# A change to a kernel

A Trainium2 kernel in Tile. Each change is traced through the code before it is run; then its result is given, and at the end why.

## The inputs

From the reference program:

~~~python
D_MODEL = 2048
BATCH = 1
SEQ = 256
DEPTH = 2
EPS = 1e-6
GDN_HEADS = 8
GDN_DK = 128
GDN_DV = 128
GDN_QK = GDN_HEADS * GDN_DK
GDN_V = GDN_HEADS * GDN_DV
GDN_CONV = 4
GDN_CHUNK = 64
M2_HEADS = 16
M2_HEADDIM = 64
M2_DINNER = M2_HEADS * M2_HEADDIM
M2_GROUPS = 2
M2_DSTATE = 128
M2_CONV = 4
M2_CHUNK = 256
HG_HEADS = 8
HG_DK = 128
HG_DV = 128
HG_QK = HG_HEADS * HG_DK
HG_V = HG_HEADS * HG_DV
HG_CHUNK = 32
MB_HEADS = 8
MB_DH = 128
MB_WIDTH = MB_HEADS * MB_DH
MB_BLOCK = 256
MB_TOPK = 3
MB_QBLOCK = 16
ROPE_THETA = 500000.0
ROPE_DIM = MB_DH // 4
MEM_LEN = 256
XA_HEADS = 4
XA_DH = 128
XA_WIDTH = XA_HEADS * XA_DH
D_FF = 5632
FFN_CONV = 3
AB_IN = 2 * GDN_QK + 2 * GDN_V + 2 * GDN_HEADS + 2 * M2_DINNER + 2 * M2_GROUPS * M2_DSTATE + M2_HEADS
AB_OUT = GDN_V + M2_DINNER
CD_IN = 2 * HG_QK + 2 * HG_V + 3 * MB_WIDTH
CD_OUT = HG_V + MB_WIDTH
kernel_name = "hybrid_gdn_ssd_hgrn2_moba_block"
F32 = jnp.float32
~~~

The reference program's inputs, by name, type and shape:

~~~text
x: float32 [1, 256, 2048]
mem: float32 [1, 256, 2048]
positions: int32 [1, 256]
norm_mix: float32 [2, 2048]
norm_mem: float32 [2, 2048]
norm_ffn: float32 [2, 2048]
mem_norm: float32 [2048]
xa_wq: float32 [2, 2048, 512]
xa_wk: float32 [2, 2048, 512]
xa_wv: float32 [2, 2048, 512]
xa_wo: float32 [2, 512, 2048]
xa_qnorm: float32 [2, 128]
xa_knorm: float32 [2, 128]
ffn_w_in: float32 [2, 2048, 11264]
ffn_conv_w: float32 [2, 3, 11264]
ffn_conv_b: float32 [2, 11264]
ffn_w_out: float32 [2, 5632, 2048]
ab_w_in: float32 [1, 2048, 6688]
ab_w_out: float32 [1, 2048, 2048]
gdn_conv_w: float32 [1, 4, 3072]
gdn_a_log: float32 [1, 8]
gdn_dt_bias: float32 [1, 8]
gdn_norm: float32 [1, 128]
m2_conv_w: float32 [1, 4, 1536]
m2_conv_b: float32 [1, 1536]
m2_dt_bias: float32 [1, 16]
m2_a_log: float32 [1, 16]
m2_d: float32 [1, 16]
m2_norm: float32 [1, 1024]
cd_w_in: float32 [1, 2048, 7168]
cd_w_out: float32 [1, 2048, 2048]
hgrn_lb: float32 [2, 1024]
hgrn_norm: float32 [1, 128]
moba_qnorm: float32 [1, 128]
moba_knorm: float32 [1, 128]
~~~

## The kernel

This version passes the check below. Parts that the changes do not touch are left out, as marked.

~~~python
import math
from contextlib import ExitStack
import numpy as np
import concourse.bass as bass
import concourse.tile as tile
from concourse import mybir
from concourse.masks import make_identity
F32 = mybir.dt.float32
F32R = mybir.dt.float32r
I32 = mybir.dt.int32
U32 = mybir.dt.uint32
AF = mybir.ActivationFunctionType
ALU = mybir.AluOpType
AX = mybir.AxisListType
PSUM = bass.MemoryType.PSUM
DRAM = bass.MemoryType.DRAM
EPS = 1e-6
NEG = -1e30
P = 128
T = 256
KD = 16
PAR = {}
# ... lines 23 to 33 left out
NPAR = _n
def _col(a):
    a = np.asarray(a)
    return np.ascontiguousarray(a.reshape(-1, P).T)
def _feat(w, cols):
    k = w.shape[0] // P
    return np.stack([w[:, c:c + P].reshape(k, P, P).transpose(1, 0, 2).reshape(P, k * P) for c in cols])
def _tok(w, c0, n):
    w = w[:, c0:c0 + 512 * n].reshape(4, 4, P, n, 512)
    return w.transpose(3, 0, 2, 1, 4).reshape(4 * n, P, 2048)
def _outp(w, kh):
    k = w.shape[0] // P
    m = 16 // kh
    w = w.reshape(k // kh, kh, P, 16 // m, m, P)
    return w.transpose(0, 3, 2, 4, 1, 5).reshape(-1, P, 2048)
# ... lines 49 to 55 left out
    def put(name, cols):
        par[:, PAR[name]:PAR[name] + cols.shape[1]] = cols
# ... lines 58 to 87 left out
    small = np.concatenate([ab[:, 4096:4112], ab[:, 6672:6688]], axis=1)
# ... lines 89 to 103 left out
ALL = ("mix0", "xa0", "ffn0", "mix1", "xa1", "ffn1")
def build(tc, A, phases=ALL):
    AHEAD = 200
    nc = tc.nc
    V, S, G, PE = nc.vector, nc.scalar, nc.gpsimd, nc.tensor
    ctx = ExitStack()
    cst = ctx.enter_context(tc.tile_pool(name="cst", bufs=1))
    rawp = ctx.enter_context(tc.tile_pool(name="rawp", bufs=5))
    hlp = ctx.enter_context(tc.tile_pool(name="hlp", bufs=3))
    wk = ctx.enter_context(tc.tile_pool(name="wk", bufs=3))
    sm = ctx.enter_context(tc.tile_pool(name="sm", bufs=2))
    psa = ctx.enter_context(tc.tile_pool(name="psa", bufs=3, space=PSUM))
    pss = ctx.enter_context(tc.tile_pool(name="pss", bufs=5, space=PSUM))
    dr = ctx.enter_context(tc.tile_pool(name="dr", bufs=1, space=DRAM))
    tp, NT, NH, NC = None, 0, 0, 0
    def t1(name, dt=F32, shape=(P, T)):
        if shape[1] == P:
            return tp.tile(list(shape), dt, name=name, tag="h", bufs=NH)
        return tp.tile(list(shape), dt, name=name, tag="t", bufs=NT)
    def tc1(name):
        return tp.tile([P, T], F32, name=name, tag="c", bufs=NC)
    def acc():
        return psa.tile([P, 512], F32, name="acc", tag="acc")
    def sps():
        return pss.tile([P, 512], F32, name="sps", tag="sps")
    chains = []
    now = 0
    def chain(gen, delay=0):
        chains.append([now + delay, gen])
    def tick():
        nonlocal now
        now += 1
        for c in list(chains):
            if c[0] <= now:
                d = next(c[1], None)
                if d is None:
                    chains.remove(c)
                else:
                    c[0] = now + d
    def until(cond):
        n = 0
        while not cond():
            tick()
            n += 1
            assert n < 10000 and (chains or cond())
    def drain():
        until(lambda: not chains)
    hT = cst.tile([P, KD, T], F32, name="hT")
    par = cst.tile([P, NPAR], F32, name="par")
# ... lines 153 to 155 left out
    xx = cst.tile([P, KD, 2, T], F32R, name="xx")
    xh, xl = xx[:, :, 0], xx[:, :, 1]
    mkT = [cst.tile([P, T], F32, name="mkT%d" % h) for h in range(4)]
    mvt = [cst.tile([P, 512], F32, name="mvt%d" % t) for t in range(2)]
    mrt = cst.tile([P, 2], F32, name="mrt")
    ident = cst.tile([P, P], F32, name="ident")
    make_identity(nc, ident)
    identr = cst.tile([32, 32], F32R, name="identr")
    V.tensor_copy(identr, ident[:32, :32])
    ones = cst.tile([P, P], F32, name="ones")
    G.memset(ones, 1.0)
    epst = cst.tile([P, 4], F32, name="epst")
# ... lines 168 to 171 left out
    eps1, eps128, halfpi = epst[:, 0:1], epst[:, 1:2], epst[:, 2:3]
    tri = cst.tile([P, P], F32, name="tri")
    G.affine_select(tri, ones, pattern=[[1, P]], compare_op=ALU.is_ge, fill=0.0, base=0, channel_multiplier=-1)
    def pc(name, j):
        o = PAR[name] + j
        return par[:, o:o + 1]
    def half(t):
        return slice(t * P, (t + 1) * P)
    def stream(ap, n=2048):
        with tc.high_priority(offset=AHEAD):
            return stream_(ap, n)
    def stream_(ap, n):
        out = []
        for s in range(0, n, 1024):
            m = min(1024, n - s)
            raw = rawp.tile([P, 1024], F32, name="raw")
            nc.sync.dma_start(raw[:, :m], ap[:, s:s + m])
            hi = hlp.tile([P, 1024], F32R, name="whi")
            lo = hlp.tile([P, 1024], F32R, name="wlo")
            split(raw[:, :m], hi[:, :m], lo[:, :m])
            out.append((hi, lo))
        return out
    def split(src, h, l):
        S.copy(h, src)
        V.tensor_sub(l, src, h.bitcast(F32))
    def wblk(hl, i):
        hi, lo = hl[i // 8]
        c = (i % 8) * P
        return hi[:, c:c + P], lo[:, c:c + P]
    def mm_feat(ps, hl, src, w0=0, K=KD):
        for k in range(K):
# ... lines 203 to 205 left out
            if isinstance(x, tuple):
                PE.matmul(ps[:, :T], lhsT=hi, rhs=x[0], start=a, stop=False)
                PE.matmul(ps[:, :T], lhsT=hi, rhs=x[1], start=False, stop=False)
                PE.matmul(ps[:, :T], lhsT=lo, rhs=x[0], start=False, stop=z)
            else:
                if z:
                    PE.matmul(ps[:, :T], lhsT=lo, rhs=x[:, 0], start=False, stop=False)
                PE.matmul(ps, lhsT=hi, rhs=x.rearrange("p a t -> p (a t)"), start=a, stop=z)
                if not z:
                    PE.matmul(ps[:, :T], lhsT=lo, rhs=x[:, 0], start=False, stop=False)
            if k % 4 == 3 or z:
                tick()
    def hsrc(k):
        return xh[:, k], xl[:, k]
    def hwide(k):
        return xx[:, k]
    def feat(ap, src=hsrc):
        ps = acc()
        mm_feat(ps, stream(ap), src)
        return ps if src is hwide else ps[:, :T]
    def evac(x, ps, rb):
        S.copy(x, ps[:, T:])
        V.tensor_add(x, x, ps[:, :T])
        V.tensor_mul(x, x, rb)
    def tok(aps, src):
        ps = [acc(), acc()]
        for c in range(4):
            hl = stream(aps[c])
            for kk in range(4):
# ... lines 235 to 239 left out
                for t in range(2):
                    PE.matmul(ps[t], lhsT=h[:, half(t)], rhs=hi, start=k == 0, stop=False)
                    PE.matmul(ps[t], lhsT=l[:, half(t)], rhs=hi, start=False, stop=False)
                    PE.matmul(ps[t], lhsT=h[:, half(t)], rhs=lo, start=False, stop=k == KD - 1)
                tick()
        return ps
    class Norm:
        def __init__(self, g, token=False):
            self.g, self.token = g, token
            self.ss = sm.tile([P, T], F32, name="ss")
        def scaled(self, k, x=None, h=None, l=None):
            x = hT[:, k] if x is None else x
            h, l = (xh, xl) if h is None else (h, l)
            g = par[:, self.g + k:self.g + k + 1]
            S.activation(h[:, k], x, AF.Copy, scale=g)
            V.scalar_tensor_tensor(l[:, k], x, g, h[:, k].bitcast(F32), op0=ALU.mult, op1=ALU.subtract)
        def square(self, k, x=None):
            x = hT[:, k] if x is None else x
            if k == 0:
                S.activation(self.ss, x, AF.Square)
            else:
                sq = wk.tile([P, T], F32, name="sq")
                S.activation(sq, x, AF.Square)
                V.tensor_add(self.ss, self.ss, sq)
        def step(self, k, x=None):
            self.scaled(k, x)
            self.square(k, x)
        def token_scale(self, rt):
            ps = sps()
            for t in range(2):
                PE.matmul(ps[:, t:t + 1], lhsT=self.ss[:, half(t)], rhs=ones[:, 0:1], start=True, stop=True)
            S.activation(rt, ps[:, :2], AF.Sqrt, scale=1.0 / 2048, bias=eps1)
            V.reciprocal(rt, rt)
        def finish(self):
            self.rb = sm.tile([P, T], F32, name="rb")
            self.rt = sm.tile([P, 2], F32, name="rt")
            chain(self.fin(), 2)
        def fin(self):
            yield 0
            ps = sps()[:, :T]
            PE.matmul(ps, lhsT=ones, rhs=self.ss, start=True, stop=True)
            S.activation(self.rb, ps, AF.Sqrt, scale=1.0 / 2048, bias=eps1)
            V.reciprocal(self.rb, self.rb)
            if self.token:
                self.token_scale(self.rt)
    def rowcol(ps, col):
        PE.transpose(ps, col.to_broadcast([P, P]), ident)
    def rows_of(cols, n):
        ps = sps()
        for t in range(2):
            PE.transpose(ps[:n, half(t)], cols[:, t], ident)
        rh, rl = (tp.tile([32, T], F32R, name="row", tag="row", bufs=4) for _ in range(2))
        split(ps[:n, :T], rh[:n], rl[:n])
        return rh, rl
    def bcast(ps, rows, n, c):
        sel = identr[:n, c:c + 1].to_broadcast([n, P])
        PE.matmul(ps, lhsT=sel, rhs=rows[0][:n], start=True, stop=False)
        PE.matmul(ps, lhsT=sel, rhs=rows[1][:n], start=False, stop=True)
    def out_proj(chunk, nh, K, src, nxt=None):
        per = 16 // nh
        for c in range(nh):
            hl = stream(chunk(c), K * per * P)
            for j in range(per):
# ... lines 303 to 306 left out
                if not isinstance(src(0), tuple):
                    V.tensor_add(hT[:, d], hT[:, d], ps[:, T:])
                if nxt is not None:
                    nxt(d)
    def rstd(dst, ss, n):
        S.activation(dst, ss, AF.Sqrt, scale=1.0 / n, bias=eps1)
        V.reciprocal(dst, dst)
    def mem_split(nm, h=None, l=None):
        for c in range(4):
            raw = rawp.tile([P, 4, T], F32, name="raw")
            nc.sync.dma_start(raw, A["memT"][:, 4 * c:4 * c + 4])
            for k in range(4):
                if h is None:
                    nm.step(4 * c + k, raw[:, k])
                else:
                    nm.scaled(4 * c + k, raw[:, k], h, l)
                if k % 2:
                    yield 1
    def head_norm(x, eps_ap):
        ss = sm.tile([P, 4], F32, name="mss")
        for h in range(4):
            sq = wk.tile([P, P], F32, name="msq")
            S.activation(sq, x[:, h], AF.Square, accum_out=ss[:, h:h + 1])
        r = sm.tile([P, 4], F32, name="mr")
        S.activation(r, ss, AF.Sqrt, scale=1.0 / 128, bias=eps_ap)
        V.reciprocal(r, r)
        return r
    def mem_keys(l):
        nm = Norm(PAR["mem_norm"])
        chain(mem_split(nm))
        yield
        until(lambda: not chains)
        kp = tok([A["xa_kv"][l, c] for c in range(4)], hsrc)
        nm.token_scale(mrt)
        gq = sm.tile([P, 1], F32, name="gq")
        V.tensor_mul(gq, pc("xa_qn", l), pc("xa_kn", l))
        kn = []
        for t in range(2):
            x = tp.tile([P, 4, P], F32, name="xk", tag="xk", bufs=2)
            S.activation(x.rearrange("p h d -> p (h d)"), kp[t], AF.Copy, scale=mrt[:, t:t + 1])
            r = head_norm(x, eps1)
            V.tensor_mul(x, x, r[:, :, None].to_broadcast([P, 4, P]))
            kn.append(x)
        def finish():
            for h in range(4):
                ps = sps()[:, :T]
                for t in range(2):
                    PE.transpose(ps[:, half(t)], kn[t][:, h], ident)
                S.activation(mkT[h], ps, AF.Copy, scale=gq)
                yield 1
        chain(finish(), 4)
    def mix_ab(nrm, nxt):
        nonlocal tp, NT, NH, NC
        NT, NH, NC = 37, 12, 12
        with tc.tile_pool(name="tpa", bufs=1) as tp_:
            tp = tp_
            mix_ab_(nrm, nxt)
    def mix_ab_(nrm, nxt):
        rb, rt = nrm.rb, nrm.rt
        win = A["ab_in"]
        ci = 0
        def proj():
            nonlocal ci
            ci += 1
            return feat(win[ci - 1])
        def conv(ps, w, b, name):
            x = wk.tile([P, T], F32, name="cx")
            V.tensor_mul(x, ps, rb)
            y = wk.tile([P, T], F32, name="cy")
            if b is None:
                S.activation(y, x, AF.Copy, scale=w(3))
            else:
                S.activation(y, x, AF.Identity, scale=w(3), bias=b)
            z = wk.tile([P, T], F32, name="cz", bufs=2)
            G.tensor_scalar(z, x, w(0), None, op0=ALU.mult)
            for s in (1, 2):
                V.scalar_tensor_tensor(y[:, s:], x[:, :T - s], w(3 - s), y[:, s:], op0=ALU.mult, op1=ALU.add)
            G.tensor_add(y[:, 3:], y[:, 3:], z[:, :T - 3])
            o = t1(name)
            S.activation(o, y, AF.Silu)
            return o
        def gate(name):
            ps = proj()
            x = wk.tile([P, T], F32, name="cx")
            V.tensor_mul(x, ps, rb)
            o = t1(name)
            S.activation(o, x, AF.Silu)
            return o
        def small(name, n=24):
            return tp.tile([P, 2, n], F32, name=name)
        tri64 = t1("tri64", shape=(P, P))
        blk64 = t1("blk64", shape=(P, P))
        add64 = t1("add64", shape=(P, P))
        addt = t1("addt", shape=(P, P))
        V.tensor_copy(tri64, tri)
        V.memset(tri64[0:64, 64:128], 0.0)
        V.memset(blk64, 0.0)
        V.memset(blk64[0:64, 0:64], 1.0)
        V.memset(blk64[64:128, 64:128], 1.0)
        V.tensor_scalar(add64, tri64, -NEG, NEG, op0=ALU.mult, op1=ALU.add)
        V.tensor_scalar(addt, tri, -NEG, NEG, op0=ALU.mult, op1=ALU.add)
        bad, e, beta, ge, rec = small("bad", 32), small("e", 32), small("beta", 8), small("ge", 8), small("rec", 8)
        s, s2, sp, ag, cum = small("s"), small("s2"), small("sp"), small("ag"), small("cum", 32)
        ea = tp.tile([P, 24], F32, name="ea")
        sdec = tp.tile([P, 4, 8], F32, name="sdec")
        egc, kdc = small("egc", 8), small("kdc", 8)
        gc, acs = cum[:, :, 0:8], cum[:, :, 16:32]
        dt = sp[:, :, 8:24]
        have = {"sc": False, "T": False}
        arow = None
        def scalars():
            raw = rawp.tile([P, 1024], F32, name="raw")
            nc.sync.dma_start(raw[:, :512], A["ab_s"])
            hi = hlp.tile([P, 1024], F32R, name="whi")
            lo = hlp.tile([P, 1024], F32R, name="wlo")
# ... lines 422 to 439 left out
            dtb = par[:, PAR["dtb"]:PAR["dtb"] + 24]
            V.tensor_add(bad[:, :, 8:], bad[:, :, 8:], dtb[:, None, :].to_broadcast([P, 2, 24]))
            V.tensor_scalar(e, bad, -1.0, None, op0=ALU.mult)
            V.tensor_tensor(e, e, bad, op=ALU.min)
            S.activation(e, e, AF.Exp)
            S.activation(ea, par[:, PAR["alog"]:PAR["alog"] + 24], AF.Exp)
            yield 1
            V.tensor_scalar(rec, e[:, :, :8], 1.0, None, op0=ALU.add)
            V.reciprocal(rec, rec)
            V.tensor_scalar(ge, bad[:, :, :8], 0.0, None, op0=ALU.is_ge)
            V.tensor_scalar(beta, e[:, :, :8], -1.0, 1.0, op0=ALU.mult, op1=ALU.add)
            V.tensor_mul(beta, beta, ge)
            V.tensor_add(beta, beta, e[:, :, :8])
            V.tensor_mul(beta, beta, rec)
            yield 1
            e2 = e[:, :, 8:]
            V.tensor_scalar(s, e2, 2.0, None, op0=ALU.add)
            V.reciprocal(s, s)
            V.tensor_mul(s, s, e2)
# ... lines 459 to 461 left out
            for c in (13, 11, 9, 7, 5, 3):
                V.scalar_tensor_tensor(sp, sp, 1.0 / c, s2, op0=ALU.add, op1=ALU.mult)
            V.scalar_tensor_tensor(sp, sp, 1.0, s, op0=ALU.add, op1=ALU.mult)
            V.tensor_scalar(s2, bad[:, :, 8:], 0.0, None, op0=ALU.max)
            V.scalar_tensor_tensor(sp, sp, 2.0, s2, op0=ALU.mult, op1=ALU.add)
            V.scalar_tensor_tensor(ag, sp, -1.0, ea[:, None, :].to_broadcast([P, 2, 24]), op0=ALU.mult, op1=ALU.mult)
            yield 2
            ps = sps()
            pcm = ps[:, 0:64].rearrange("p (t c) -> p t c", t=2)
            for t in range(2):
# ... lines 472 to 474 left out
                if t:
                    PE.matmul(pcm[:, t, 16:32], lhsT=ones, rhs=ag[:, 0, 8:24], start=False, stop=True)
            pg = ps[:, 64:96].rearrange("p (c h) -> p c h", c=4)
            for c in range(4):
                o = 64 * (c % 2)
                PE.matmul(pg[:, c], lhsT=blk64[:, o:o + 1].to_broadcast([P, P]), rhs=ag[:, c // 2, 0:8],
                          start=True, stop=True)
            yield 1
            V.tensor_copy(cum, pcm)
            S.activation(sdec, pg, AF.Exp)
            S.activation(egc, gc, AF.Exp)
            V.tensor_sub(kdc, cum[:, :, 8:16], gc)
            S.activation(kdc, kdc, AF.Exp)
            have["sc"] = True
        qT, kT, kt, AT = [], [], [None] * 8, [None] * 8
        rqk = small("rqk", 16)
        rk = rqk[:, :, 8:16]
        rke = small("rke", 8)
        rc = [tp.tile([P, 2, 4, 4], F32, name="rc%d" % g) for g in range(2)]
        Ld, LO = ([tp.tile([P, 8, 32], F32, name=n, tag=n, bufs=2) for _ in range(2)] for n in ("Ld", "LO"))
        nposted = [0, 0]
        npair = [0, 0]
        def qk_post(h):
            x, y = qT[h], kT[h]
            sq = wk.tile([P, T], F32, name="sq")
            S.activation(sq, x, AF.Square)
            yield 3
            g = h // 4
            ps = sps()
            for t in range(2):
                PE.matmul(ps[:, T + t:T + t + 1], lhsT=sq[:, half(t)], rhs=ones[:, 0:1], start=True, stop=True)
            for t in range(2):
                PE.transpose(ps[:, half(t)], y[:, half(t)], ident)
            kt[h] = t1("ktok")
            S.copy(kt[h], ps[:, :T])
            V.tensor_copy(rqk[:, :, h], ps[:, T:T + 2])
            for t in range(2):
                ks = wk.tile([P, P], F32, name="msq")
                S.activation(ks, kt[h][:, half(t)], AF.Square, accum_out=rqk[:, t, 8 + h:9 + h])
            nposted[g] += 1
        def group(g):
            while nposted[g] < 4 or not have["sc"]:
                yield 1
            hs = slice(4 * g, 4 * g + 4)
            v = rqk.rearrange("p t (j c) -> p t j c", j=2)
            S.activation(v[:, :, 0, hs], v[:, :, 0, hs], AF.Sqrt, scale=128.0, bias=eps128)
            S.activation(v[:, :, 1, hs], v[:, :, 1, hs], AF.Sqrt, bias=eps1)
            for j in range(2):
                V.reciprocal(v[:, :, j, hs], v[:, :, j, hs])
            R = rc[g]
            V.tensor_mul(R[:, :, 0], v[:, :, 1, hs], beta[:, :, hs])
            V.tensor_copy(R[:, :, 1], v[:, :, 0, hs])
            V.tensor_copy(R[:, :, 2], gc[:, :, hs])
            V.tensor_mul(R[:, :, 3], v[:, :, 0, hs], egc[:, :, hs])
            V.tensor_mul(rke[:, :, hs], v[:, :, 1, hs], egc[:, :, hs])
            V.tensor_mul(kdc[:, :, hs], kdc[:, :, hs], v[:, :, 1, hs])
            yield 3
            rows = rows_of(R.rearrange("p t a b -> p t (a b)"), 16)
            yield 2
            for h in range(4 * g, 4 * g + 4):
                chain(pair(h, rows))
                yield 2
        def pair(h, rows):
            hh = h % 4
            p1, p2 = sps(), sps()
            bcast(p1[:, :T], rows, 16, hh)
            bcast(p1[:, T:], rows, 16, 4 + hh)
            bcast(p2[:, :T], rows, 16, 8 + hh)
            bcast(p2[:, T:], rows, 16, 12 + hh)
            yield 1
            kb, qs, E = tc1("kb"), tc1("qs"), tc1("E")
            V.tensor_mul(kb, kT[h], p1[:, :T])
            V.tensor_mul(qs, qT[h], p1[:, T:])
            for t in range(2):
                V.scalar_tensor_tensor(E[:, half(t)], p2[:, half(t)], gc[:, t, h:h + 1], add64,
                                       op0=ALU.subtract, op1=ALU.add)
            V.tensor_mul(qT[h], qT[h], p2[:, T:])
            S.activation(E, E, AF.Exp)
            E3 = E.rearrange("p (t c) -> p t c", t=2)
            V.tensor_mul(E3, E3, rk[:, :, h:h + 1].to_broadcast([P, 2, P]))
            yield 2
            ps = sps()
            for t in range(2):
                c = half(t)
                PE.matmul(ps[:, c], lhsT=kT[h][:, c], rhs=kb[:, c], start=True, stop=True)
                PE.matmul(ps[:, T + t * P:T + (t + 1) * P], lhsT=kT[h][:, c], rhs=qs[:, c], start=True, stop=True)
            yield 1
            AT[h] = t1("AT")
            V.tensor_mul(AT[h], ps[:, T:], E)
            p3 = ps[:, :T].rearrange("p (t c) -> p t c", t=2)
            for b in range(4):
                q = slice(32 * b, 32 * b + 32)
                V.tensor_mul(Ld[h // 4][q, 2 * hh:2 * hh + 2, :], p3[q, :, q], E3[q, :, q])
            for c in range(2):
                q, r = slice(64 * c, 64 * c + 32), slice(64 * c + 32, 64 * c + 64)
                V.tensor_mul(LO[h // 4][q, 2 * hh:2 * hh + 2, :], p3[q, :, r], E3[q, :, r])
            npair[h // 4] += 1
        TT = [None, None]
        def inverse(g):
            while npair[g] < 4:
                yield 1
            d1 = dr.tile([4, 8, 32, 32], F32, name="d1_%d" % g)
            d2 = dr.tile([4, 8, 32, 32], F32, name="d2_%d" % g)
            for b in range(4):
                nc.sync.dma_start(d1[b].rearrange("g j i -> j g i"), Ld[g][32 * b:32 * b + 32])
            big = tp.tile([P, 1536], F32, name="big", tag="big", bufs=1)
            Lp = big[:, :1024].rearrange("p (a b) -> p a b", a=32)
            X = big[:, 1024:1280].rearrange("p (a b) -> p a b", a=32)
# ... lines 583 to 590 left out
            for i in range(1, 32):
                m = min(i, 8)
                tv = tmp[:, :m * (i + 1)].rearrange("p (n j) -> p n j", n=m)
                V.tensor_mul(tv, X[:, :i + 1, :m].rearrange("p j n -> p n j"),
                             Lp[:, :i + 1, i][:, None, :].to_broadcast([P, m, i + 1]))
                V.tensor_reduce(X[:, i, :m], tv, axis=AX.X, op=ALU.add, negate=True)
                if i % 2 == 0:
                    yield 1
            for u in range(4):
                nc.sync.dma_start(d2.rearrange("b g i n -> (b g) i n")[:, :, 8 * u:8 * u + 8], X[32 * u:32 * u + 32])
            Bd = tp.tile([P, 8, 32], F32, name="Bd")
# ... lines 602 to 604 left out
            BT = tp.tile([P, 8, 32], F32, name="BT")
            V.transpose(BT.rearrange("p g n -> p (g n)"), Bd.rearrange("p g n -> p (g n)"))
            TTt = tp.tile([P, 1536], F32, name="TT", tag="big", bufs=1)[:, :1024].rearrange("p (g n) -> p g n", g=8)
            G.memset(TTt, 0.0)
            zp = sps()[:, :T].rearrange("p (g n) -> p g n", g=8)
            for j in range(8):
                for c in range(2):
                    a, b = slice(64 * c, 64 * c + 32), slice(64 * c + 32, 64 * c + 64)
                    PE.matmul(zp[b, j], lhsT=LO[g][a, j], rhs=Bd[a, j], start=True, stop=True,
                              tile_position=(64 * c, 64 * c + 32))
            yield 1
            Z = tp.tile([P, 8, 32], F32, name="Z")
            for c in range(2):
                b = slice(64 * c + 32, 64 * c + 64)
                V.tensor_copy(Z[b], zp[b])
            bb, nb = (tp.tile([P, 8], F32, name=n) for n in ("bb", "nb"))
# ... lines 621 to 624 left out
            for j in range(8):
                for c in range(2):
                    a, b = slice(64 * c, 64 * c + 32), slice(64 * c + 32, 64 * c + 64)
                    PE.matmul(zp[a, j], lhsT=Z[b, j], rhs=BT[b, j], start=True, stop=True,
                              tile_position=(64 * c + 32, 64 * c))
            yield 1
            for b in range(4):
                q = slice(32 * b, 32 * b + 32)
                V.tensor_mul(TTt[q, :, q], BT[q], bb[q, :, None].to_broadcast([32, 8, 32]))
            for c in range(2):
                a = slice(64 * c, 64 * c + 32)
                V.tensor_mul(TTt[a, :, 64 * c + 32:64 * c + 64], zp[a], nb[a, :, None].to_broadcast([32, 8, 32]))
            TT[g] = TTt
        vt, gz = [None] * 8, [None] * 8
        oh, ol = [None] * 8, [None] * 8
        active = 0
        ndone = 0
        def v_post(h, x):
            yield 3
            ps = sps()[:, :T]
            for t in range(2):
                PE.transpose(ps[:, half(t)], x[:, half(t)], ident)
            vt[h] = t1("vtok")
            S.copy(vt[h], ps)
        def heads():
            for h in range(8):
                while active >= 3 or vt[h] is None or TT[h // 4] is None:
                    yield 1
                chain(head(h))
                yield 2
        def head(h):
            nonlocal active
            active += 1
            ps = sps()
            w, u = tc1("wT"), tc1("u")
            te = tc1("te")
            for t in range(2):
                V.tensor_scalar(te[:, half(t)], TT[h // 4][:, 2 * (h % 4) + t], rke[:, t, h:h + 1], None, op0=ALU.mult)
                PE.matmul(ps[:, half(t)], lhsT=TT[h // 4][:, 2 * (h % 4) + t], rhs=vt[h][:, half(t)], start=True, stop=True)
            yield 1
            for t in range(2):
                PE.matmul(ps[:, T + t * P:T + (t + 1) * P], lhsT=kt[h][:, half(t)], rhs=te[:, half(t)],
                          start=True, stop=True)
            yield 1
            S.copy(u, ps[:, :T])
            S.copy(w, ps[:, T:])
            vn = u
            St = [None]
            for c in range(4):
                t, q = c // 2, slice(64 * (c % 2), 64 * (c % 2) + 64)
                cs = half(t)
                if c:
                    ps = sps()[:, :P]
                    PE.matmul(ps, lhsT=w[:, cs], rhs=St[c], start=True, stop=True)
                    yield 1
                    V.tensor_sub(vn[q, cs], u[q, cs], ps[q, :])
                if c < 3:
                    v2 = t1("v2", shape=(P, P))
                    V.tensor_scalar(v2[q], vn[q, cs], kdc[q, t, h:h + 1], None, op0=ALU.mult)
                    yield 1
                    ps = sps()[:, :P]
                    PE.matmul(ps, lhsT=kt[h][q, cs], rhs=v2[q], start=True, stop=True)
                    yield 1
                    Sn = t1("S", shape=(P, P))
                    if c == 0:
                        V.tensor_copy(Sn, ps)
                    else:
                        V.scalar_tensor_tensor(Sn, St[c], sdec[:, c, h:h + 1], ps, op0=ALU.mult, op1=ALU.add)
                    St.append(Sn)
                    yield 1
            yield 1
            po = sps()[:, :T]
            for t in range(2):
                cs = half(t)
                PE.matmul(po[:, cs], lhsT=vn[:, cs], rhs=AT[h][:, cs], start=True, stop=False)
                for c in ((1,), (2, 3))[t]:
                    qs = slice(c * 64, c * 64 + 64)
                    PE.matmul(po[:, qs], lhsT=St[c], rhs=qT[h][:, qs], start=False, stop=c in (1, 3))
            active -= 1
            yield 1
            o = tc1("o")
            S.copy(o, po)
            sq = wk.tile([P, T], F32, name="sq")
            S.activation(sq, o, AF.Square)
            yield 2
            ps = sps()[:, :T]
            PE.matmul(ps, lhsT=ones, rhs=sq, start=True, stop=True)
            yield 1
            r = wk.tile([P, T], F32, name="rr")
            rstd(r, ps, 128)
            V.scalar_tensor_tensor(o, o, pc("gdn_norm", 0), r, op0=ALU.mult, op1=ALU.mult)
            chain(head_gate(h, o))
        def head_gate(h, o):
            nonlocal ndone
            while gz[h] is None:
                yield 1
            V.tensor_mul(o, o, gz[h])
            a, b = t1("oh", F32R), t1("ol", F32R)
            split(o, a, b)
            oh[h], ol[h] = a, b
            ndone += 1
        xbc, mz, xdt = [], [None] * 8, [None] * 8
        cb = [None, None]
        ys = [None] * 8
        yh, yl = [None] * 8, [None] * 8
        nydone = 0
        def x_post(i):
            ps = sps()[:, :T]
            for t in range(2):
                PE.transpose(ps[:, half(t)], xbc[4 + i][:, half(t)], ident)
            yield 1
            x = tp.tile([P, T], F32, name="xdt", bufs=2)
            V.tensor_mul(x.rearrange("p (t h c) -> p t h c", t=2, h=2),
                         ps.rearrange("p (t h c) -> p t h c", t=2, h=2),
                         dt[:, :, 2 * i:2 * i + 2, None].to_broadcast([P, 2, 2, 64]))
            xdt[i] = x
        def ssd():
            while not have["sc"] or len(xbc) < 4:
                yield 1
            rows = rows_of(acs, 16)
            yield 3
            for g in range(2):
                Bm, Cm = xbc[g], xbc[2 + g]
                ps = sps()
                PE.matmul(ps[:, :T], lhsT=Bm[:, :P], rhs=Cm, start=True, stop=True)
                PE.matmul(ps[:, T:T + P], lhsT=Bm[:, P:], rhs=Cm[:, P:], start=True, stop=True)
                yield 1
                c = t1("cb"), t1("cb2", shape=(P, P))
                S.copy(c[0], ps[:, :T])
                S.copy(c[1], ps[:, T:T + P])
                cb[g] = c
            for i in range(8):
                while len(xbc) < 5 + i:
                    yield 3
                yield from x_post(i)
                py = sps()[:, :T]
                for hh in range(2):
                    hd = 2 * i + hh
                    ps = sps()[:, :T]
                    bcast(ps, rows, 16, hd)
                    yield 1
                    E0, E1 = tc1("E0"), t1("E1", shape=(P, P))
                    a0, a1 = acs[:, 0, hd:hd + 1], acs[:, 1, hd:hd + 1]
                    V.scalar_tensor_tensor(E0[:, :P], ps[:, :P], a0, addt, op0=ALU.subtract, op1=ALU.add)
                    V.tensor_scalar(E0[:, P:], ps[:, P:T], a0, None, op0=ALU.subtract)
                    V.scalar_tensor_tensor(E1, ps[:, P:T], a1, addt, op0=ALU.subtract, op1=ALU.add)
                    S.activation(E0, E0, AF.Exp)
                    S.activation(E1, E1, AF.Exp)
                    V.tensor_mul(E0, E0, cb[i // 4][0])
                    V.tensor_mul(E1, E1, cb[i // 4][1])
                    yield 2
                    x = xdt[i]
                    q = slice(64 * hh, 64 * hh + 64)
                    PE.matmul(py[q, :], lhsT=x[:, 64 * hh:64 * hh + 64], rhs=E0, start=True, stop=False)
                    PE.matmul(py[q, P:], lhsT=x[:, P + 64 * hh:P + 64 * hh + 64], rhs=E1, start=False, stop=True)
                yield 1
                y = t1("y")
                V.scalar_tensor_tensor(y, xbc[4 + i], pc("m2_d", i), py, op0=ALU.mult, op1=ALU.add)
                ys[i] = y
        def ssd_out():
            nonlocal nydone
            for g in range(2):
                ssg = tc1("ssg")
                for tl in range(4):
                    i = 4 * g + tl
                    while ys[i] is None or mz[i] is None:
                        yield 1
                    y = ys[i]
                    V.tensor_mul(y, y, mz[i])
                    if tl == 0:
                        S.activation(ssg, y, AF.Square)
                    else:
                        sq = wk.tile([P, T], F32, name="sq")
                        S.activation(sq, y, AF.Square)
                        V.tensor_add(ssg, ssg, sq)
                yield 2
                ps = sps()[:, :T]
                PE.matmul(ps, lhsT=ones, rhs=ssg, start=True, stop=True)
                yield 1
                r = wk.tile([P, T], F32, name="rr")
                rstd(r, ps, 512)
                for tl in range(4):
                    i = 4 * g + tl
                    y = ys[i]
                    V.scalar_tensor_tensor(y, y, pc("m2_norm", i), r, op0=ALU.mult, op1=ALU.mult)
                    yh[i], yl[i] = t1("yh", F32R), t1("yl", F32R)
                    split(y, yh[i], yl[i])
# ... lines 812 to 821 left out
        for g in range(2):
            for h in range(4 * g, 4 * g + 4):
                for j in range(2):
                    ps = proj()
                    x = conv(ps, lambda w, c=j * 8 + h: pc("gdn_cw", w * 24 + c), None, "qk")
                    (qT, kT)[j].append(x)
                chain(qk_post(h))
            for h in range(4 * g, 4 * g + 4):
# ... lines 830 to 847 left out
    def mix_cd(nrm, nxt):
        nonlocal tp, NT, NH
        NT, NH = 50, 20
        with tc.tile_pool(name="tpc", bufs=1) as tp_:
            tp = tp_
            mix_cd_(nrm, nxt)
    def mix_cd_(nrm, nxt):
        rb, rt = nrm.rb, nrm.rt
        wf = A["cd_f"]
        lb = tp.tile([P, 4, 8], F32, name="lb")
        a0, a1 = par[:, PAR["lb"]:PAR["lb"] + 8], par[:, PAR["lb"] + 8:PAR["lb"] + 16]
# ... lines 859 to 866 left out
        posi = tp.tile([P, 2], I32, name="posi")
        nc.sync.dma_start(posi, A["pos"])
        posf = tp.tile([P, 2], F32, name="posf")
        V.tensor_copy(posf, posi)
        inv = tp.tile([P, 16], F32, name="inv")
        for i in range(16):
            G.memset(inv[:, i:i + 1], float(np.float32(math.exp(-math.log(500000.0) * 2 * i / 32))))
        rope = tp.tile([P, 4, 2, 16], F32, name="rope")
# ... lines 875 to 902 left out
        G.affine_select(cau, cau, pattern=[[-1, P]], compare_op=ALU.is_ge, fill=NEG, base=0, channel_multiplier=1)
        ATz = [tp.tile([P, T], F32, name="ATz%d" % i) for i in range(3)]
        for z in ATz:
            G.memset(z, 0.0)
        def fx(ap):
            ps = feat(ap)
            x = wk.tile([P, T], F32, name="cx")
            V.tensor_mul(x, ps, rb)
            return x
        hv = []
        def hi_proj(g):
            ps = tok([A["cd_hi"][4 * g + c] for c in range(4)], hsrc)
            v = [t1("hv%d" % t) for t in range(4)]
            for t in range(2):
                for j in range(2):
                    S.activation(v[2 * t + j], ps[t][:, T * j:T * j + T], AF.Copy, scale=rt[:, t:t + 1])
            hv.append(v)
        def vslice(h, t):
            v = hv[h // 4][2 * t + (h % 4) // 2]
            return v[:, (h % 2) * P:(h % 2) * P + P]
# ... lines 923 to 926 left out
        def hgrn_f(h, x):
            f = t1("f")
            S.activation(f, x, AF.Sigmoid)
            V.tensor_scalar(f, f, lb[:, 1, h:h + 1], lb[:, 0, h:h + 1], op0=ALU.mult, op1=ALU.add)
            kx = t1("kx")
            V.tensor_scalar(kx, f, -1.0, 1.0, op0=ALU.mult, op1=ALU.add)
            S.activation(f, f, AF.Ln)
            b = t1("b")
            V.tensor_tensor_scan(b, rst, f, 0.0, op0=ALU.mult, op1=ALU.add)
            return kx, b
        def hgrn(h, qe, kx, b):
# ... lines 938 to 946 left out
            ebl = tp.tile([P, 8], F32, name="ebl", bufs=3)
# ... lines 948 to 983 left out
            sq = wk.tile([P, T], F32, name="sq")
# ... lines 985 to 989 left out
            r = wk.tile([P, T], F32, name="rr")
# ... lines 991 to 993 left out
        def hgrn_gate(h):
            nonlocal ngate
            while ho[h] is None:
                yield 1
            o = ho[h]
            V.tensor_mul(o, o, zg[h])
            a, b = t1("hgh", F32R), t1("hgl", F32R)
            split(o, a, b)
            gates[h] = (a, b)
            ngate += 1
        mo = [None] * 8
        nmo = 0
        def qk_norm(ps, gain, outs):
            xn = []
            for t in range(2):
                x = tp.tile([P, 4, P], F32, name="mx", tag="mx", bufs=5)
# ... lines 1010 to 1012 left out
            for t in range(2):
# ... lines 1014 to 1021 left out
                w = tp.tile([P, 4, 4, 16], F32, name="rw", bufs=2)
# ... lines 1023 to 1029 left out
            for h in range(4):
# ... lines 1031 to 1036 left out
                yield 1
        def attend(g, qT, kT, v):
            while len(qT) < 4 or len(kT) < 4 or len(v) < 2:
                yield 1
            for h in range(4):
                chain(attend_head(4 * g + h, qT[h], kT[h], [x[:, h] for x in v]))
                yield 4
        def attend_head(hd, q, k, v):
# ... lines 1045 to 1054 left out
            m = sm.tile([P, 4], F32, name="mmx")
# ... lines 1056 to 1091 left out
        for g in range(2):
# ... lines 1093 to 1098 left out
            for t in range(2):
                x = tp.tile([P, 4, P], F32, name="mv", tag="mx", bufs=5)
# ... lines 1101 to 1115 left out
    def xa(l, nrm, nxt):
        nonlocal tp
        with tc.tile_pool(name="xap%d" % l, bufs=1) as xp:
# ... lines 1119 to 1121 left out
            def attend(h, q):
                sq = wk.tile([P, T], F32, name="sq")
# ... lines 1124 to 1132 left out
                m = sm.tile([P, 4, 2], F32, name="xm", bufs=4)
# ... lines 1134 to 1137 left out
                pm = xp.tile([P, 2, T], F32, name="pm", bufs=2)
# ... lines 1139 to 1150 left out
                pT = xp.tile([P, 2, T], F32, name="pT", bufs=4)
# ... lines 1152 to 1157 left out
                a, b = (xp.tile([P, T], F32R, name="xa%s%d" % (n, h)) for n in "hl")
                split(po, a, b)
                at[h] = (a, b)
            memh, meml = (xp.tile([P, KD, T], F32R, name=n) for n in ("memh", "meml"))
            chain(mem_split(Norm(PAR["mem_norm"]), memh, meml))
            for h in range(4):
                ps = feat(A["xa_q"][l, h])
                q = xp.tile([P, T], F32, name="xq", bufs=4)
# ... lines 1166 to 1174 left out
    def ffn(l, nrm, nxt):
        rb = nrm.rb
        with tc.tile_pool(name="ffp%d" % l, bufs=2) as fp:
            def w_in(q):
                g = fp.tile([P, 11, 2, T], F32R, name="g")
                for f in range(11):
                    us = []
                    for hf in range(2):
# ... lines 1183 to 1186 left out
                        x = wk.tile([P, T], F32, name="cx")
                        evac(x, ps, rb)
                        y = wk.tile([P, T], F32, name="cy")
# ... lines 1190 to 1197 left out
            def w_out(q, g):
                out_proj(lambda d: A["ff_out"][l, q, d], 16, 11, lambda k: g[:, k],
                         nxt if q == 3 else None)
# ... lines 1201 to 1207 left out
    def new_norm(ph):
        return Norm(gains[ph[:-1]] + 16 * int(ph[-1]), token=ph.startswith("mix"))
# ... lines 1210 to 1216 left out
        tp = wk
# ... lines 1218 to 1236 left out
def kernel(**inputs):
# ... lines 1238 to 1241 left out
    A = {}
    for k, v in arrays.items():
        A[k[3:-5]] = nc.dram_tensor(k, v.shape, mybir.dt.from_np(v.dtype), kind="ExternalInput").ap()
    A["out"] = nc.dram_tensor("out_0_dram", (P, KD, T), F32, kind="ExternalOutput").ap()
# ... lines 1246 to 1251 left out
~~~

## The check

Each version is built for the chip and then run in the instruction-level simulator with its race detector on. The run must end, and the outputs must be finite and agree with the reference within bounds. A version can fail by a data race, a semaphore race, a deadlock, NaN or inf, wrong values, a read of memory that it has not written, or a refusal by the build. The simulator fills memory that was never written with NaN and refuses most reads of bytes that still belong to an earlier tile. Tile gives a tile its slot at its first write; tiles of one tag take their slots in the order in which the code first writes them, while other ready work may be reordered; a deadlock over slots is found when the kernel is built.

## Change 1, to the kernel above

~~~diff
--- before.py
+++ after.py
@@ -357,7 +357,7 @@
         chain(finish(), 4)
     def mix_ab(nrm, nxt):
         nonlocal tp, NT, NH, NC
-        NT, NH, NC = 37, 12, 12
+        NT, NH, NC = 35, 8, 10
         with tc.tile_pool(name="tpa", bufs=1) as tp_:
             tp = tp_
             mix_ab_(nrm, nxt)
@@ -489,7 +489,7 @@
         qT, kT, kt, AT = [], [], [None] * 8, [None] * 8
         rqk = small("rqk", 16)
         rk = rqk[:, :, 8:16]
-        rke = small("rke", 8)
+        rke, lrg = small("rke", 8), small("lrg", 8)
         rc = [tp.tile([P, 2, 4, 4], F32, name="rc%d" % g) for g in range(2)]
         Ld, LO = ([tp.tile([P, 8, 32], F32, name=n, tag=n, bufs=2) for _ in range(2)] for n in ("Ld", "LO"))
         nposted = [0, 0]
@@ -517,6 +517,8 @@
                 yield 1
             hs = slice(4 * g, 4 * g + 4)
             v = rqk.rearrange("p t (j c) -> p t j c", j=2)
+            S.activation(lrg[:, :, hs], v[:, :, 1, hs], AF.Ln, bias=eps1)
+            V.scalar_tensor_tensor(lrg[:, :, hs], lrg[:, :, hs], -0.5, gc[:, :, hs], op0=ALU.mult, op1=ALU.subtract)
             S.activation(v[:, :, 0, hs], v[:, :, 0, hs], AF.Sqrt, scale=128.0, bias=eps128)
             S.activation(v[:, :, 1, hs], v[:, :, 1, hs], AF.Sqrt, bias=eps1)
             for j in range(2):
@@ -545,13 +547,11 @@
             kb, qs, E = tc1("kb"), tc1("qs"), tc1("E")
             V.tensor_mul(kb, kT[h], p1[:, :T])
             V.tensor_mul(qs, qT[h], p1[:, T:])
-            for t in range(2):
-                V.scalar_tensor_tensor(E[:, half(t)], p2[:, half(t)], gc[:, t, h:h + 1], add64,
-                                       op0=ALU.subtract, op1=ALU.add)
+            E3 = E.rearrange("p (t c) -> p t c", t=2)
+            V.tensor_add(E3, p2[:, :T].rearrange("p (t c) -> p t c", t=2), add64[:, None, :].to_broadcast([P, 2, P]))
             V.tensor_mul(qT[h], qT[h], p2[:, T:])
-            S.activation(E, E, AF.Exp)
-            E3 = E.rearrange("p (t c) -> p t c", t=2)
-            V.tensor_mul(E3, E3, rk[:, :, h:h + 1].to_broadcast([P, 2, P]))
+            for t in range(2):
+                S.activation(E3[:, t], E3[:, t], AF.Exp, bias=lrg[:, t, h:h + 1])
             yield 2
             ps = sps()
             for t in range(2):
@@ -659,7 +659,7 @@
             w, u = tc1("wT"), tc1("u")
             te = tc1("te")
             for t in range(2):
-                V.tensor_scalar(te[:, half(t)], TT[h // 4][:, 2 * (h % 4) + t], rke[:, t, h:h + 1], None, op0=ALU.mult)
+                S.activation(te[:, half(t)], TT[h // 4][:, 2 * (h % 4) + t], AF.Copy, scale=rke[:, t, h:h + 1])
                 PE.matmul(ps[:, half(t)], lhsT=TT[h // 4][:, 2 * (h % 4) + t], rhs=vt[h][:, half(t)], start=True, stop=True)
             yield 1
             for t in range(2):
@@ -696,23 +696,27 @@
             po = sps()[:, :T]
             for t in range(2):
                 cs = half(t)
-                PE.matmul(po[:, cs], lhsT=vn[:, cs], rhs=AT[h][:, cs], start=True, stop=False)
+                PE.matmul(po[:, cs], lhsT=AT[h][:, cs], rhs=vn[:, cs], start=True, stop=False)
                 for c in ((1,), (2, 3))[t]:
-                    qs = slice(c * 64, c * 64 + 64)
-                    PE.matmul(po[:, qs], lhsT=St[c], rhs=qT[h][:, qs], start=False, stop=c in (1, 3))
+                    q = slice(64 * (c % 2), 64 * (c % 2) + 64)
+                    PE.matmul(po[q, cs], lhsT=qT[h][:, c * 64:c * 64 + 64], rhs=St[c], start=False, stop=c in (1, 3))
             active -= 1
             yield 1
-            o = tc1("o")
-            S.copy(o, po)
-            sq = wk.tile([P, T], F32, name="sq")
-            S.activation(sq, o, AF.Square)
+            m = sm.tile([P, 2], F32, name="om", bufs=4)
+            for t in range(2):
+                sq = wk.tile([P, P], F32, name="msq")
+                S.activation(sq, po[:, half(t)], AF.Square, accum_out=m[:, t:t + 1])
+            rstd(m, m, 128)
+            on = tc1("on")
+            for t in range(2):
+                S.activation(on[:, half(t)], po[:, half(t)], AF.Copy, scale=m[:, t:t + 1])
             yield 2
             ps = sps()[:, :T]
-            PE.matmul(ps, lhsT=ones, rhs=sq, start=True, stop=True)
-            yield 1
-            r = wk.tile([P, T], F32, name="rr")
-            rstd(r, ps, 128)
-            V.scalar_tensor_tensor(o, o, pc("gdn_norm", 0), r, op0=ALU.mult, op1=ALU.mult)
+            for t in range(2):
+                PE.transpose(ps[:, half(t)], on[:, half(t)], ident)
+            yield 1
+            o = tc1("o")
+            S.activation(o, ps, AF.Copy, scale=pc("gdn_norm", 0))
             chain(head_gate(h, o))
         def head_gate(h, o):
             nonlocal ndone
@@ -742,6 +746,8 @@
             while not have["sc"] or len(xbc) < 4:
                 yield 1
             rows = rows_of(acs, 16)
+            nacs = small("nacs", 16)
+            V.tensor_scalar(nacs, acs, -1.0, None, op0=ALU.mult)
             yield 3
             for g in range(2):
                 Bm, Cm = xbc[g], xbc[2 + g]
@@ -749,34 +755,35 @@
                 PE.matmul(ps[:, :T], lhsT=Bm[:, :P], rhs=Cm, start=True, stop=True)
                 PE.matmul(ps[:, T:T + P], lhsT=Bm[:, P:], rhs=Cm[:, P:], start=True, stop=True)
                 yield 1
-                c = t1("cb"), t1("cb2", shape=(P, P))
-                S.copy(c[0], ps[:, :T])
-                S.copy(c[1], ps[:, T:T + P])
-                cb[g] = c
+                cb[g] = tp.tile([P, 3 * P], F32, name="cb%d" % g)
+                S.copy(cb[g], ps[:, :3 * P])
             for i in range(8):
                 while len(xbc) < 5 + i:
                     yield 3
                 yield from x_post(i)
+                pr = sps()
+                for hh in range(2):
+                    bcast(pr[:, hh * T:(hh + 1) * T], rows, 16, 2 * i + hh)
+                yield 1
+                E = tp.tile([P, 2, 3, P], F32, name="E3", bufs=1)
+                pr = pr.rearrange("p (h t c) -> p h t c", h=2, t=2)
+                V.tensor_add(E[:, :, 0:3:2], pr, addt[:, None, None, :].to_broadcast([P, 2, 2, P]))
+                for hh in range(2):
+                    hd = 2 * i + hh
+                    a0, a1 = nacs[:, 0, hd:hd + 1], nacs[:, 1, hd:hd + 1]
+                    S.activation(E[:, hh, 0], E[:, hh, 0], AF.Exp, bias=a0)
+                    S.activation(E[:, hh, 1], pr[:, hh, 1], AF.Exp, bias=a0)
+                    S.activation(E[:, hh, 2], E[:, hh, 2], AF.Exp, bias=a1)
+                E = E.rearrange("p h t c -> p h (t c)")
+                V.tensor_mul(E, E, cb[i // 4][:, None, :].to_broadcast([P, 2, 3 * P]))
+                yield 2
+                x = xdt[i]
                 py = sps()[:, :T]
                 for hh in range(2):
-                    hd = 2 * i + hh
-                    ps = sps()[:, :T]
-                    bcast(ps, rows, 16, hd)
-                    yield 1
-                    E0, E1 = tc1("E0"), t1("E1", shape=(P, P))
-                    a0, a1 = acs[:, 0, hd:hd + 1], acs[:, 1, hd:hd + 1]
-                    V.scalar_tensor_tensor(E0[:, :P], ps[:, :P], a0, addt, op0=ALU.subtract, op1=ALU.add)
-                    V.tensor_scalar(E0[:, P:], ps[:, P:T], a0, None, op0=ALU.subtract)
-                    V.scalar_tensor_tensor(E1, ps[:, P:T], a1, addt, op0=ALU.subtract, op1=ALU.add)
-                    S.activation(E0, E0, AF.Exp)
-                    S.activation(E1, E1, AF.Exp)
-                    V.tensor_mul(E0, E0, cb[i // 4][0])
-                    V.tensor_mul(E1, E1, cb[i // 4][1])
-                    yield 2
-                    x = xdt[i]
                     q = slice(64 * hh, 64 * hh + 64)
-                    PE.matmul(py[q, :], lhsT=x[:, 64 * hh:64 * hh + 64], rhs=E0, start=True, stop=False)
-                    PE.matmul(py[q, P:], lhsT=x[:, P + 64 * hh:P + 64 * hh + 64], rhs=E1, start=False, stop=True)
+                    PE.matmul(py[q, :], lhsT=x[:, 64 * hh:64 * hh + 64], rhs=E[:, hh, :T], start=True, stop=False)
+                    PE.matmul(py[q, P:], lhsT=x[:, P + 64 * hh:P + 64 * hh + 64], rhs=E[:, hh, T:],
+                              start=False, stop=True)
                 yield 1
                 y = t1("y")
                 V.scalar_tensor_tensor(y, xbc[4 + i], pc("m2_d", i), py, op0=ALU.mult, op1=ALU.add)
~~~

### Trace

1. Hunks in order.
- Pools: tag "t" 37→35, tag "h" 12→8, tag "c" 12→10.
- `lrg` [P,2,8] is added. `group` fills it with Ln, then scale and subtract.
- `pair`: E becomes an add of `add64` plus Exp with bias `lrg`, and the multiply by `rk` goes.
- `head`: `te` moves to ScalarE. `po` is now [token, v], then per-token norm into `on`, transpose, `o`.
- `ssd`: `nacs` is added. `cb[g]` is one 384-column tile, `pr` one full bank for two heads, and E a [P,2,3,P] tile named "E3" with bufs=1. Tags lose `cb`, `cb2`, `E0` and `E1`.

2. Is `lrg` right? It reads `v[:, :, 1, hs]` before the Sqrt overwrites it in place. It holds -0.5·ln(ss+eps) − gc, and exp(row + mask + lrg) equals exp(row − gc + mask)·(ss+eps)^-0.5, the old product with `rk`. `group` writes it before it chains `pair`. Bias is a [P,1] SBUF slice, legal on ScalarE. This closes.

3. The E add in `pair` has one PSUM input and a zero-step broadcast of `add64`, so the Trainium skill's limit of one PSUM tensor input for VectorE holds. `E3` is defined before its uses.

4. `te`: Copy with a per-partition scale is the same number as the old multiply.

5. `po`: lhsT = AT [s,t], rhs = vn [s,v], giving [t,v]. For c=1, t=0 and q=64:128, with lhsT `qT[:, 64:128]`. For c=2, t=1 and q=0:64. For c=3, t=1 and q=64:128. Outputs are 64 rows by 128 columns, and St is [k,v]. The start for t=1 clears bits of the whole bank, but the t=0 group has already had its c=1 add, and PE matmuls complete in order. Values are right.

6. Norm: squares are summed along v per token into `m[:, t:t+1]`, both columns are written, then `rstd(m, m, 128)`. After the transpose the partition is v, so scaling by `gdn_norm` per partition matches the old layout. Both transposes fill columns 0:256 before `o` reads them.

7. `ssd`: `S.copy(cb[g], ps[:, :3 * P])` reads 384 columns. The two matmuls wrote 0:256 and 256:384, so all are written. E slots 0 and 2 get `pr[...,0]` and `pr[...,1]` plus `addt`, and slot 1 gets Exp straight from `pr[:, hh, 1]`. Biases are -a0, -a0, -a1, matching the old E0 and E1. The flattened E gives `:T` for slots 0,1 and `T:` for slot 2. The add has three free dims, as does the printed multiply in `x_post`. E with one buffer is used by one sequential generator, and its reads precede the next write.

8. Space: freed are 2·1024 + 4·512 + 2·1024 = 6144 bytes. Added are cb 2·1536 and E3 3072, also 6144, plus `lrg` 64, `nacs` 128 and `om` 32. The growth is about 224 bytes. The full total cannot be formed with tiles left out.

9. Tag "t" loses exactly the two long-lived `cb` tiles and two slots, so nothing tightens there while both of those would be live. Tag "c" loses one user, `E0`, and two slots, so it is one tighter. `w` and `u` take slots only at `S.copy`, so three heads hold six, plus `te`, `on` and perhaps `ssg`, and `kb`, `qs` and `E` of any pair then running. Without a pair running, that is near 8 or 9 of 10 in the group 0 phase. Any `o` waiting on `gz` depends on unprinted lines.

10. Tag "h" held tri64, blk64, add64, addt, two cb2, one E1, and the heads' v2 and S. After `scalars`, tri64 and blk64 appear finished, though part of `scalars` is left out. Before, with ssd running, 12 − 2 − 2 − 1 = 7 slots were left for heads. Now 8 − 2 (add64 is needed by group 1's pairs, addt by ssd) = 6. Do three heads fit in six?

11. Ticks inside a head: v2 at 2, S1 at 4, v2 at 6, S2 at 8, v2 at 10, S3 at 12, `po` at 15. Each v2 is last read one tick later. Every S stays live until `po`, since `rhs=St[c]` reads St[1], St[2] and St[3] there. `heads` chains a head every 2 ticks up to three active, so h1 lags by 2 and h2 by 4 once TT[0] and vt are there.
- Tick 10: h0 v2, h1 S2, h2 v2. With h0's S1,S2 and h1's and h2's S1 that is seven for a moment. h0's v2 is freed by its own matmul at tick 11, which waits on nothing later.
- Tick 12: h0 writes S3. Live are h0 S1,S2,S3, h1 S1,S2 and h2 S1, six in all. Next in code order h1 writes its third v2, the seventh. No slot.

12. What can free one? Of the heads' six, only the `po` matmuls free one, and h0's come first, at tick 15. They do not read h1's v2, so reordering might rescue this. But `po` is an "sps" tile. h1's `PE.matmul(ps, lhsT=kt[h][q, cs], rhs=v2[q], ...)` at tick 13 is the first write of an earlier "sps" tile, and it needs that v2. Tiles of one tag are first written in code order, so `po` of h0 waits for h1's ps, which waits for h1's v2, which waits for a slot that `po` of h0 must free. A cycle.

13. Would the same reasoning condemn the old count? With seven, h1's v2 gets the last slot. Its matmul at tick 13 frees it and h2's S2 takes it. At tick 14 h1's S3 is the eighth and waits, and the next first-written "sps" tile is h0's `po` at tick 15, which frees three. So seven suffices and six does not; before ssd starts the old code had even more.

14. Does the stagger of 2 occur? Lines 830 to 847 order the v and gate projections and are left out. `inverse` alone yields about 15 times for its loop, after pairs and groups, while a projection ticks four times. So vt[0..2] are likely ready when TT[0] is set, and the three heads then start 2 ticks apart. If vt arrived later, the heads would spread and six could do.

15. Weighing: the arithmetic rewrites hold. The fault expected first is a slot cycle found at build, through tag "h" cut to 8 against three heads holding S tiles, chained through the "sps" order. Residual doubt lies in the unprinted projection order and the 224-byte growth. The forecast is a deadlock.

Verdict before the run: it deadlocks (chance of passing: 32 in 100).

### Result

The version deadlocked.

~~~text
DeadlockException: Deadlock detected!
Tile big_2922 (needed by I-2927, InstMemset from kernel.py::586) is waiting for a slot of tag 'big' (without tag= or offset=, a tile's tag is its name) of pool 'tpa' (bufs=1); all of that tag's slots are held by TT_2132.
Tile v2_2664 (needed by I-2665, InstTensorScalarPtr from kernel.py::683) is waiting for a slot of tag 'h' of pool 'tpa' (bufs=8); all of that tag's slots are held by S_2384, S_2460, S_2506, S_2511, S_2594, S_2661, add64_201, addt_202.
Tile cy_3195 (needed by I-3196, InstActivation from kernel.py::379) is waiting for a slot of tag 'cy' (without tag= or offset=, a tile's tag is its name) of pool 'wk' (bufs=3); all of that tag's slots are held by cy_2846, cy_3001, cy_3098.
Tile cz_3437 (needed by I-3438, InstTensorScalarPtr from kernel.py::381) is waiting for a slot of tag 'cz' (without tag= or offset=, a tile's tag is its name) of pool 'wk' (bufs=2); all of that tag's slots are held by cz_3197, cz_3308.
Tile cx_3537 (needed by I-3538, InstTensorTensor from kernel.py::374) is waiting for a slot of tag 'cx' (without tag= or offset=, a tile's tag is its name) of pool 'wk' (bufs=3); all of that tag's slots are held by cx_3193, cx_3304, cx_3433.
Tile acc_3791 (needed by I-3804, InstMatmult from kernel.py::207) is waiting for a slot of tag 'acc' (without tag= or offset=, a tile's tag is its name) of pool 'psa' (bufs=3); all of that tag's slots are held by acc_3444, acc_3548, acc_3660.
Tile whi_3925 (needed by I-3927, InstTensorCopy from kernel.py::195) is waiting for a slot of tag 'whi' (without tag= or offset=, a tile's tag is its name) of pool 'hlp' (bufs=3); all of that tag's slots are held by whi_3794, whi_3800, whi_3919.
Tile raw_4278 (needed by I-4279, InstDMACopy from kernel.py::188) is waiting for a slot of tag 'raw' (without tag= or offset=, a tile's tag is its name) of pool 'rawp' (bufs=5); all of that tag's slots are held by raw_3923, raw_4043, raw_4049, raw_4159, raw_4165.
[cut]
~~~

## Trying a fix

Steps 11 and 12 found it. `v2_2664`, refused at line 683, is likely head 1's third `v2`; the six held `S` tiles with `add64_201` and `addt_202` fill the eight slots of tag `h`. The `big` and projection waits likely follow from it. The message is cut. A seventh slot for the heads is needed.

~~~diff
--- before.py
+++ after.py
@@ -358,5 +358,5 @@
     def mix_ab(nrm, nxt):
         nonlocal tp, NT, NH, NC
-        NT, NH, NC = 35, 8, 10
+        NT, NH, NC = 35, 9, 10
         with tc.tile_pool(name="tpa", bufs=1) as tp_:
             tp = tp_
@@ -738,5 +738,5 @@
                 PE.transpose(ps[:, half(t)], xbc[4 + i][:, half(t)], ident)
             yield 1
-            x = tp.tile([P, T], F32, name="xdt", bufs=2)
+            x = tp.tile([P, T], F32, name="xdt", bufs=1)
             V.tensor_mul(x.rearrange("p (t h c) -> p t h c", t=2, h=2),
                          ps.rearrange("p (t h c) -> p t h c", t=2, h=2),
~~~

With nine slots the third `v2` of head 1 is written and freed by its matmul, head 2's `S` takes the slot, and head 0's `po` comes before any "sps" tile that needs a blocked `S`. The slot costs 512 bytes; one `xdt` buffer returns 1024, and its tiles are used strictly one after another by `ssd`. The remaining risk is tag `c` at ten, where an `o` waiting for its gate could fill it, and a hidden numeric fault. A pass is likelier than not. Chance of passing: 68 in 100.

The patched version stopped with an error in the simulator.

~~~text
RuntimeError: I-2794: start=True matmul into sps_2791 clears the has_written bits of its PSUM bank on partitions 0-127 while an accumulation group is still open there (no stop=True yet): that group's next start=False matmul would overwrite its partial sums instead of accumulating
~~~

### A second try, on top of the first

The first fault is gone: the slots close, and a fault that the deadlock hid now shows in `head`. The message is whole. Counted from the tile `sps_2791`, I-2794 fits the third matmul of `po`: 2792 opens `po[:, cs]` for t=0 on partitions 0-127, 2793 adds c=1 with stop on rows 64 to 127 only, and 2794 starts t=1 over 0-127. Rows 0 to 63 never had a stop. The old layout put tokens on columns, so its stop matmul covered every partition. Change 1's transposed `po` set this off. The t=0 sums were finished, so the values stood, but the group was left open; t=1 ends likewise only if c=2 stops. One repair is to close each row range before a start clears it. Giving each chunk its own start and stop on its 64 rows does so and relies on no leftover bits. In `ssd`, `py` already stops on the rows it started.

~~~diff
--- before.py
+++ after.py
@@ -695,10 +695,10 @@
             yield 1
             po = sps()[:, :T]
-            for t in range(2):
-                cs = half(t)
-                PE.matmul(po[:, cs], lhsT=AT[h][:, cs], rhs=vn[:, cs], start=True, stop=False)
-                for c in ((1,), (2, 3))[t]:
-                    q = slice(64 * (c % 2), 64 * (c % 2) + 64)
-                    PE.matmul(po[q, cs], lhsT=qT[h][:, c * 64:c * 64 + 64], rhs=St[c], start=False, stop=c in (1, 3))
+            for c in range(4):
+                cs = half(c // 2)
+                q = slice(64 * (c % 2), 64 * (c % 2) + 64)
+                PE.matmul(po[q, cs], lhsT=AT[h][:, c * 64:c * 64 + 64], rhs=vn[:, cs], start=True, stop=c == 0)
+                if c:
+                    PE.matmul(po[q, cs], lhsT=qT[h][:, c * 64:c * 64 + 64], rhs=St[c], start=False, stop=True)
             active -= 1
             yield 1
~~~

Each start now covers 64 rows whose earlier group has stopped, and c=2 and c=3 clear bits only over sums already finished, whose data stays. All 64-row by 128-column blocks of `po` are written before the norm reads them, with the same products as before. Two matmuls more per head change no tile count, and the slots were already granted in the last run. What remains is a wrong value or a further refusal in the rewritten `ssd`. A pass is likely. Chance of passing: 84 in 100.

The patched version passed the check.

The run confirms that nine "h" slots and the single `xdt` buffer build, and that `po` passes; nothing was run on a chip. The patch cures the deadlock. For the open group it only quiets the check, since the values stood. It gives up the overlap that a second `xdt` buffer allowed; no run tested that hunk alone. Before the last patch t=1 too was left open on rows 0 to 63, since `stop=c in (1, 3)` leaves c=2 without a stop.

## Why change 1 failed

Two rules decide it. By the stated check, a tile takes its slot at its first write, in code order within a tag; `NH` 12 left room for that before. By the second message, a start is refused where an unstopped group shares its bank and partitions. The passing kernel was safe there because tokens lay on columns, so its c=1 stop covered all partitions before the t=1 start.

On a chip. The build stops while the instructions are being ordered, so no program exists and nothing reaches a chip.

The trace in hindsight. The forecast was right, with the right cause. Steps 11 and 12 decided it, and the near ids `S_2506` and `S_2511` fit two heads writing in one tick. Step 13's claim that seven suffices agrees with the patched version, whose nine less two passed.

Step 5 has the values right but not the verdict: it checked which sums were complete, not which partitions had a stop, and so missed the refusal that the deadlock hid.

Step 9 is false in "it is one tighter": `E0` leaves but `on` joins, so tag "c" keeps its number of users and loses two slots; its ten slots passed. Step 8's "`om` 32" omits padding to 32 bytes per tile: four buffers take 128, so growth is likely 320 bytes. Step 14 rested on left-out lines for the stagger; the held tiles bear it out.

To carry over. When a change cuts the slots of a tag shared by staggered generators, list the live tiles tick by tick, including long-lived constants, and check whether the write that frees them must follow, in another tag's first-write order, a tile that needs the missing slot. When a change reshapes a matmul output, check that all partitions that a start opened get a stop before another start touches them in that bank. The values are harmed only where the open group still has a start=False matmul to come there.
